# Two-layer modulated transformer: differential attention, neighbourhood attention, squared-ReLU MLPs

A Trainium2 kernel in Tile, and a series of changes to it. Each change is traced through the code, then its result is given.

The kernel runs two layers over 640 tokens in five tiles of 128: four sample tiles in the grid order of `x_rows`, and one prompt tile. Each product with a projection or MLP weight takes, per slice of K, three TensorE matmuls over a rounded high part and a low remainder, made by ScalarE and by VectorE or GpSimd, and accumulated in PSUM, whose tags are `g`, `s` and `t`. Weights pass through three `raw` slots into two `w` slots. Modulation columns after the first norm's, and gates, come from `w_ada` in generators (`ada_cols`, `ada_fma`) stepped between other work, with gates passing through the DRAM tile `gate_d`. Semaphores follow from the tracked reads and writes of tiles, so the order in which the Python code writes and reads a tile decides which data a reader gets.

## The inputs

The reference program's inputs, by name, type and shape:

~~~text
x_prompt: float32 [1, 128, 1024]
x_sample: float32 [1, 512, 1024]
cache_diff_k: float32 [1, 1, 128, 8, 128]
cache_diff_v: float32 [1, 1, 128, 8, 128]
cache_na_k: float32 [1, 1, 128, 16, 64]
cache_na_v: float32 [1, 1, 128, 16, 64]
c: float32 [1, 1024]
c_ctx: float32 [1024]
w_ada: float32 [2, 1024, 6144]
b_ada: float32 [2, 6144]
norm_mix_g: float32 [2, 1024]
norm_mlp_g: float32 [2, 1024]
w_fc1: float32 [2, 1024, 4096]
w_fc2: float32 [2, 4096, 1024]
w_qkv_diff: float32 [1, 1024, 3072]
w_o_diff: float32 [1, 1024, 1024]
q_norm_diff_g: float32 [1, 64]
k_norm_diff_g: float32 [1, 64]
lambda_q1: float32 [1, 64]
lambda_k1: float32 [1, 64]
lambda_q2: float32 [1, 64]
lambda_k2: float32 [1, 64]
subln_g: float32 [1, 128]
w_qkv_na: float32 [1, 1024, 3072]
w_o_na: float32 [1, 1024, 1024]
q_norm_na_g: float32 [1, 64]
k_norm_na_g: float32 [1, 64]
rel_bias_na: float32 [1, 16, 15, 31]
~~~

## The kernel

This version passes the check below. Parts that the changes do not touch are left out, as marked.

~~~python
import numpy as np
import concourse.bass as bass
import concourse.tile as tile
from concourse import mybir
from concourse.masks import make_identity
F32 = mybir.dt.float32
F32R = mybir.dt.float32r
AF = mybir.ActivationFunctionType
ALU = mybir.AluOpType
AX = mybir.AxisListType
PSUM = bass.MemoryType.PSUM
DRAM = bass.MemoryType.DRAM
P = 128
D = 1024
KT = D // P
NT = 5
NTOK = NT * P
HALF = NTOK // 2
ROWS = 8
NG = 8
WC = 384
FIRST = ((0, 384), (384, 384), (768, 256))
CHUNKS = ((0, 384), (384, 256), (640, 384))
NEG = -1e30
EPS = 1e-6
LAMBDA_INIT = 0.2
class Kernel:
    def __init__(self, tc, I, O):
        self.tc, self.nc, self.I, self.O = tc, tc.nc, I, O
        self.unit, self.events, self.early = 0, [], []
        self.engines = (mybir.EngineType.PE, mybir.EngineType.DVE, mybir.EngineType.Activation, mybir.EngineType.Pool)
    def split(self, hi, lo, src, eng=None):
        self.nc.scalar.activation(hi, src, AF.Copy)
        (eng or self.nc.vector).tensor_tensor(lo, src, hi.bitcast(F32), ALU.subtract)
    def at(self, delay, fn):
        self.events.append((self.unit + delay, len(self.events), fn))
    def tick(self):
        self.unit += 1
        due = sorted(e for e in self.events if e[0] <= self.unit)
        self.events = [e for e in self.events if e[0] > self.unit]
        for _, _, fn in due:
            fn()
    def load_raw(self, src):
        a, b = src.shape[1], src.shape[2]
        raw = self.wpool.tile([P, 3 * WC], F32, tag="raw", bufs=self.WRAW, name="raw")
        rv = raw[:, : a * b].rearrange("p (a b) -> p a b", a=a)
        self.nc.sync.dma_start(rv, src)
        return rv
    def load_piece(self, src, hi, lo):
        self.split(hi, lo, self.load_raw(src))
    def load_block(self, w, r0, c0, cols):
        view = w.rearrange("(k p) n -> p k n", p=P)
        wt = self.wpool.tile([P, 2, KT, WC], F32R, tag="w", bufs=2, name="w")
        for k0, k1 in ((0, 3), (3, 6), (6, 8)):
            src = view[:, r0 // P + k0 : r0 // P + k1, c0 : c0 + cols]
            self.load_piece(src, wt[:, 0, k0:k1, :cols], wt[:, 1, k0:k1, :cols])
        return lambda kt: (wt[:, 0, kt, :cols], wt[:, 1, kt, :cols])
    def block_steps(self, w, r0, c0, cols, out, eng=None, reps=1):
# ... lines 59 to 64 left out
        wt = self.wpool.tile([P, 2, KT, WC], F32R, tag="w", bufs=2, name="w")
# ... lines 66 to 70 left out
    def load_qkv(self, l, g, pool):
        view = self.I["w_qkv_diff" if l == 0 else "w_qkv_na"][0].rearrange("(k p) n -> p k n", p=P)
        raws = []
        for i in range(3):
            raws.append(self.load_raw(view[:, :, i * D + g * P : i * D + (g + 1) * P]))
            yield
        wt = self.wpool.tile([P, 2, KT, WC], F32R, tag="w", bufs=2, name="w")
        self.wqkv[g] = lambda kt: (wt[:, 0, kt], wt[:, 1, kt])
        for i in range(3):
            hi, lo = (wt[:, b, :, i * P : (i + 1) * P] for b in range(2))
            self.nc.scalar.activation(hi, raws[i], AF.Copy)
            for k in range(0, KT, 2):
                if i in pool:
                    ks = slice(k, k + 2)
                    self.nc.gpsimd.tensor_tensor(lo[:, ks], raws[i][:, ks], hi[:, ks].bitcast(F32), ALU.subtract)
                elif k == 0:
                    self.nc.vector.tensor_tensor(lo, raws[i], hi.bitcast(F32), ALU.subtract)
                yield
    def rsqrt(self, out, ss, scale):
        nc = self.nc
        n = out.shape[1]
        v = self.small.tile([P, 8], F32, tag="var", bufs=6, name="var")
        nc.vector.tensor_scalar(v[:, :n], ss, scale, EPS, ALU.mult, ALU.add)
        nc.gpsimd.tensor_tensor(out, v[:, :n], self.mhalf[:, :n], ALU.pow)
    def pin(self, mark):
        ins = self.nc.cur_bb.bb.instructions
        if mark is not None:
            last = {}
            for i in ins[mark:]:
                if i.engine not in self.engines:
                    continue
                if i.engine in last:
                    info = mybir.DependencyInfo(mybir.DependencyClass.NoSync, mybir.DependencyReason.DATA)
                    self.tc.add_manual_dep(i, last[i.engine], info, reason="order of the attention pipeline")
                last[i.engine] = i.name
        return len(ins)
    def tmp(self):
        tag, bufs, cols = self.gt
        return self.scr.tile([P, cols], F32, tag=tag, bufs=bufs, name="tmp")
    def psum_g(self, n):
        return self.psum.tile([P, 512], F32, tag="g", bufs=self.PG, name="ps_g")[:, :n]
    def product_steps(self, ps, act, t, w, k0=0, k1=KT, first=True, last=True):
        for kt in range(k0, k1):
            (ahi, alo), (bhi, blo) = act(kt, t), w(kt)
            for a, b, i in ((ahi, bhi, 0), (ahi, blo, 1), (alo, bhi, 2)):
                self.nc.tensor.matmul(ps, a, b, start=first and kt == k0 and i == 0, stop=last and kt == k1 - 1 and i == 2)
                self.tick()
                yield
    def product(self, act, t, w, n):
        ps = self.psum_g(n)
        for _ in self.product_steps(ps, act, t, w):
            pass
        return ps
    def psum_t(self):
        return self.psum.tile([P, 4, P], F32, tag="t", bufs=self.PT, name="ps_t")
    def setup(self, sp):
        nc, I, c = self.nc, self.I, self.const
        self.ab = {}
        for l in range(2):
            for w in range(2):
                ab = c.tile([P, 2, 2, 8], F32, name=f"ab{l}{w}")
                self.ab[l, w] = ab
        r1 = sp.tile([16, P], F32, name="r1")
# ... lines 134 to 136 left out
        self.ident = c.tile([P, P], F32, name="ident")
        make_identity(nc, self.ident)
        self.mhalf = c.tile([P, 8], F32, name="mhalf")
        nc.vector.memset(self.mhalf, -0.5)
        self.ones = c.tile([P, P], F32, name="ones")
        nc.vector.memset(self.ones, 1.0)
        self.cond = c.tile([P, 8, 32], F32, name="cond")
# ... lines 144 to 146 left out
        cc = sp.tile([P, 2, 8], F32, name="cc")
        nc.vector.tensor_copy(cc, pt[:, 0, 0:16].rearrange("p (c k) -> p c k", c=2))
        e = sp.tile([P, 2, 8], F32, name="e")
# ... lines 150 to 152 left out
        self.silu = c.tile([P, 2, 8], F32, name="silu")
# ... lines 154 to 156 left out
        r2 = sp.tile([32, P], F32, name="r2")
        nc.sync.dma_start(r2[0:16], I["norm_mix_g"].rearrange("l (k p) -> (l k) p", p=P))
        nc.sync.dma_start(r2[16:32], I["norm_mlp_g"].rearrange("l (k p) -> (l k) p", p=P))
        r3 = sp.tile([96, P], F32, name="r3")
        nc.sync.dma_start(r3, I["b_ada"].rearrange("l (k p) -> (l k) p", p=P))
        self.sel = c.tile([P, 2 + 2 * P], F32, name="sel")
# ... lines 163 to 167 left out
        cols = c.tile([P, 32], F32, name="cols")
        nc.vector.tensor_copy(cols, pt[:, 0, 0:32])
        self.bada = c.tile([P, 2, 48], F32, name="bada")
        nc.vector.tensor_copy(self.bada, pt[:, 1, 0:96].rearrange("p (l k) -> p l k", l=2))
        self.gains = [cols[:, 16 * w : 16 + 16 * w].rearrange("p (l k) -> p l k", l=2) for w in range(2)]
    def setup_diff(self, sp):
        nc, I, c = self.nc, self.I, self.const
        self.rope = self.hold.tile([P, 4, 2, 2, 64], F32, name="rope")
        self.gain = c.tile([P, 2, 2, 64], F32, name="gain")
        self.gsub = c.tile([P, P], F32, name="gsub")
        self.nlam = c.tile([P, 1], F32, name="nlam")
        cs = sp.tile([P, 4, 2, 64], F32, name="cs")
        nc.sync.dma_start(cs, I["rope_cs"].rearrange("t p s d -> p t s d"))
        graw = sp.tile([P, 2, 2, 64], F32, name="graw")
# ... lines 182 to 184 left out
        lq = sp.tile([P, 4, 64], F32, name="lq")
# ... lines 186 to 191 left out
        gsw = sp.tile([P, 2, 2, 2, 16], F32, name="gsw")
# ... lines 193 to 200 left out
        lp = sp.tile([P, 2, 64], F32, name="lp")
        lv = lq.rearrange("p (m s) d -> p m s d", s=2)
        nc.vector.tensor_tensor(lp, lv[:, :, 0], lv[:, :, 1], ALU.mult)
        ls = sp.tile([P, 2], F32, name="ls")
# ... lines 205 to 209 left out
    def expand_bias(self, pool):
        nc = self.nc
        rv = self.I["rel_bias_na"][0].rearrange("(a h) r c -> a (h r) c", a=2)
        rb = pool.tile([120, 2, 31], F32, name="rb")
        for a in range(2):
            nc.sync.dma_start(rb[:, a], rv[a])
        raw = pool.tile([48, 16 * 15 * 8], F32, tag="tq", bufs=1, name="ohr")[0:32, 0 : 32 * 48]
        nc.sync.dma_start(raw, self.I["pick"].rearrange("a k q -> a (k q)"))
        yield
        yield
        rt = pool.tile([32, 16, 15], F32, name="rt")
        nc.vector.memset(rt, NEG)
        pt = self.psum_t()
        for a in range(2):
            nc.tensor.transpose(pt[0:31, a, 0:120], rb[:, a], self.ident[0:120, 0:120])
        nc.vector.tensor_copy(rt[0:31].rearrange("p (a h) r -> p a (h r)", a=2), pt[0:31, 0:2, 0:120])
        rs = pool.tile([32, 2, 16, 15], F32R, name="rs")
        self.split(rs[:, 0], rs[:, 1], rt)
        oh = pool.tile([32, 32, 48], F32R, name="oh")
        nc.vector.tensor_copy(oh.rearrange("a k q -> a (k q)"), raw)
        yield
        tqd = self.dram.tile([48, 16, 4, 120], F32, name="tqd")
        for g in range(4):
            tq = pool.tile([48, 16, 15, 8], F32, tag="tq", bufs=1, name="tq")
            for k0 in range(0, 8, 2):
                pt = self.psum_t().rearrange("p a b -> p (a b)")
                for k in range(2):
                    for b in range(2):
                        w = rs[:, b].rearrange("p h r -> p (h r)")
                        nc.tensor.matmul(pt[0:48, k * 240 : k * 240 + 240], oh[:, g * 8 + k0 + k], w, start=b == 0, stop=b == 1)
                nc.vector.tensor_copy(tq[:, :, :, k0 : k0 + 2], pt[0:48, 0:480].rearrange("p (k h r) -> p h r k", k=2, h=16))
                yield
            nc.sync.dma_start(tqd[:, :, g], tq.rearrange("p h r c -> p h (r c)"))
        yield
        for r in range(ROWS):
            src = tqd.rearrange("(a c) b g x -> a (c b g) x", a=6)[:, :, (7 - r) * 8 : (7 - r) * 8 + 64]
            nc.sync.dma_start(self.ball[:, r].rearrange("a c b (g x) -> a (c b g) x", g=4), src)
            yield
    def ada_products(self, pr, ws, h):
        for j, w in enumerate(ws):
            self.nc.tensor.matmul(pr[32 * j : 32 * j + 32], self.cond[:, 4 * h + j], w, start=h == 0, stop=h == 1)
    def cols_out(self, l, vec, k0, n, pv):
        nc = self.nc
        which = vec // 3
        ks = slice(k0, k0 + n)
        bias = self.bada[:, l, vec * 8 + k0 : vec * 8 + k0 + n]
        for ci in range(2):
            dst = self.ab[l, which][:, ci, 1 - vec % 3, ks]
            if vec % 3 == 0:
                nc.vector.tensor_tensor(dst, pv[:, :, ci], bias, ALU.add)
            else:
                nc.vector.scalar_tensor_tensor(dst, pv[:, :, ci], 1.0, bias, ALU.add, ALU.add)
                nc.vector.tensor_tensor(dst, dst, self.gains[which][:, l, ks], ALU.mult)
    def to_cols(self, l, vec, c0, n, rows):
        pv = self.psum_t()[:, 0, 0 : 2 * n // P].rearrange("p (k c) -> p k c", c=2)
        for k in range(n // P):
            self.nc.tensor.matmul(pv[:, k], rows[:, k * P : (k + 1) * P], self.sel[:, 0:2], start=True, stop=True)
        self.cols_out(l, vec, c0 // P, n // P, pv)
    def ada_cols(self, jobs, pool, ahead):
        nc = self.nc
        units = [(*job, c0, kh) for job in jobs for c0 in range(0, D, 256) for kh in range(2)]
        raws = []
        def load():
            if len(raws) < len(units):
                l, vec, c0, kh = units[len(raws)]
                raw = pool.tile([P, 4, 256], F32, tag="fraw", bufs=ahead, name="fraw")
                src = self.I["w_ada"][l, kh * 512 : kh * 512 + 512, vec * D + c0 : vec * D + c0 + 256]
                nc.sync.dma_start(raw, src.rearrange("(k p) n -> p k n", p=P))
                raws.append(raw)
        for _ in range(ahead):
            load()
        yield
        for i, (l, vec, c0, kh) in enumerate(units):
            if kh == 0:
                pr = self.psum_t().rearrange("p a b -> p (a b)")[:, 0:256]
            self.ada_products(pr, [raws[i][:, k] for k in range(4)], kh)
            load()
            if kh == 1:
                rows = pool.tile([P, 256], F32, tag="ftmp", bufs=2, name="rows")
                nc.scalar.activation(rows, pr, AF.Copy)
                yield
                if vec % 3 < 2:
                    self.to_cols(l, vec, c0, 256, rows)
                else:
                    pb = self.psum_t().rearrange("p a b -> p (a b)")[0:2, 0:256]
                    nc.tensor.matmul(pb, self.sel[:, 0:2], rows, start=True, stop=True)
                    cs = slice(vec * D + c0, vec * D + c0 + 256)
                    row = pool.tile([2, 256], F32, tag="grow", bufs=2, name="grow")
                    nc.sync.dma_start(row, self.I["b_ada"][l : l + 1, cs].partition_broadcast(2))
                    nc.vector.tensor_tensor(row, pb, row, ALU.add)
                    nc.sync.dma_start(self.gate_d[l, vec // 3, :, c0 : c0 + 256], row)
            yield
    def ada_fma(self, jobs, pool, ahead, gate=None, share=False, wait=()):
        nc = self.nc
        units = [(job, kt) for job in jobs for kt in range(KT)]
        raws = []
        def load():
            (l, vec, h), kt = units[len(raws)]
            raw = pool.tile([P, 512], F32, tag="fraw", bufs=ahead + 1, name="fraw")
            nc.sync.dma_start(raw, self.I["w_ada"][l, kt * P : (kt + 1) * P, vec * D + h * 512 : vec * D + h * 512 + 512])
            raws.append(raw)
        def finish(l, vec, h, acc):
            c0 = vec * D + h * 512
            if vec % 3 < 2:
                pv = self.small.tile([P, 4, 2], F32, tag="pv", bufs=2, name="pv")
                for ci in range(2):
                    pt = self.psum_t()
                    for k in range(4):
                        nc.tensor.transpose(pt[:, k], acc[:, ci, k * P : (k + 1) * P], self.ident)
                    nc.vector.tensor_reduce(pv[:, :, ci], pt, AX.X, ALU.add)
                self.cols_out(l, vec, h * 4, 4, pv)
                return
            pb = self.psum_g(256)
            row = pool.tile([P, 512], F32, tag="ftmp", bufs=2, name="row")[:, 0:256]
            for j in range(4):
                cs = slice(j % 2 * 256, j % 2 * 256 + 256)
                src = self.I["b_ada"][l : l + 1, c0 + cs.start : c0 + cs.stop]
                nc.sync.dma_start(row[32 * j : 32 * j + 32], src.partition_broadcast(32))
                nc.tensor.matmul(pb[32 * j : 32 * j + 32], self.ones[:, 0:32], acc[:, j // 2, cs], start=True, stop=True)
            nc.vector.tensor_tensor(row, pb, row, ALU.add)
            for j in range(4):
                dst = self.gate_d[l, vec // 3, j // 2 : j // 2 + 1, h * 512 + j % 2 * 256 : h * 512 + j % 2 * 256 + 256]
                nc.sync.dma_start(dst, row[32 * j : 32 * j + 1])
            if l == 0 and h == 1:
                self.load_gate(0, gate)
        for _ in range(ahead):
            load()
        yield
        done = None
        for i, (job, kt) in enumerate(units):
            if i + ahead < len(units):
                load()
            raw = raws[i]
            s = [self.silu[:, ci, kt : kt + 1] for ci in range(2)]
            if kt == 0:
                acc = pool.tile([P, 2, 512], F32, tag="acc", bufs=2, name="acc")
                nc.vector.tensor_scalar(acc[:, 0], raw, s[0], None, ALU.mult)
                nc.scalar.activation(acc[:, 1], raw, AF.Identity, scale=s[1])
            else:
                nc.vector.scalar_tensor_tensor(acc[:, 0], raw, s[0], acc[:, 0], ALU.mult, ALU.add)
                tmp = pool.tile([P, 512], F32, tag="ftmp", bufs=2, name="ftmp")
                nc.scalar.activation(tmp, raw, AF.Identity, scale=s[1])
                (nc.vector if share and kt % 3 == 2 else nc.gpsimd).tensor_tensor(acc[:, 1], acc[:, 1], tmp, ALU.add)
            if done and kt == dict(wait).get(i // KT, 4):
                finish(*done)
            if kt == KT - 1:
                done = (*job, acc)
            yield
        finish(*done)
        yield
    def load_gate(self, l, gate):
        for ci in range(2):
            self.nc.sync.dma_start(gate[ci], self.gate_d[l, 1, ci : ci + 1].partition_broadcast(P))
    def norm(self, x, t, ab):
        nc = self.nc
        sl = slice(t * P, (t + 1) * P)
        ab = ab[:, 1 if t == 4 else 0]
        xn = self.npool.tile([P, D], F32, tag="A", bufs=2, name="xn")
        ss = self.small.tile([P, 1], F32, tag="ss", bufs=5, name="ss")
        rstd = self.small.tile([P, 1], F32, tag="rstd", bufs=5, name="rstd")
        hfs = {}
        def scale():
            self.rsqrt(rstd, ss, 1.0 / D)
            nc.vector.tensor_scalar(xn, x, rstd, None, ALU.mult)
        def affine(half):
            pt = self.psum_t()
            hf = hfs[half] = self.npool.tile([P, 4, P], F32, tag="hf", bufs=3, name="hf")
            for k in range(4):
                kt = half * 4 + k
                nc.tensor.transpose(pt[:, k], xn[:, kt * P : (kt + 1) * P], self.ident)
            for k in range(4):
                kt = half * 4 + k
                a, b = ab[:, 0, kt : kt + 1], ab[:, 1, kt : kt + 1]
                if half:
                    nc.scalar.activation(hf[:, k], pt[:, k], AF.Identity, scale=a, bias=b)
                else:
                    nc.vector.tensor_scalar(hf[:, k], pt[:, k], a, b, ALU.mult, ALU.add)
        def parts(half):
            ks = slice(half * 4, half * 4 + 4)
            self.split(self.hT[:, 0, ks, sl], self.hT[:, 1, ks, sl], hfs[half], nc.gpsimd if half else None)
        nc.scalar.activation(xn, x, AF.Square, accum_out=ss)
        self.at(9, scale)
        self.at(28, lambda: affine(0))
        self.at(32, lambda: affine(1))
        self.at(34, lambda: parts(0))
        self.at(34, lambda: parts(1))
    def x_rows(self, ap, t):
        if t == 4:
            return [(slice(0, P), ap)]
        v = ap.rearrange("(r c) d -> r c d", r=ROWS)
        return [(slice(h * 64, h * 64 + 64), v[:, 16 * t + 8 * h : 16 * t + 8 * h + 8]) for h in range(2)]
    def load_x(self, t, pool):
        x = pool.tile([P, D], F32, tag="x", bufs=5, name="x")
        src = self.I["x_prompt"][0] if t == 4 else self.I["x_sample"][0]
        for sl, v in self.x_rows(src, t):
            self.nc.sync.dma_start(x[sl], v)
        return x
    def first_norm(self, sp, mark):
# ... lines 408 to 411 left out
        def load(k):
            for _ in range(k):
                (vec, c0, n), h = units[len(raws) // 2], len(raws) % 2
                raw = sp.tile([P, 4 * WC], F32, tag="araw", bufs=7, name="araw")
                rv = raw[:, : 4 * n].rearrange("p (k n) -> p k n", n=n)
                nc.sync.dma_start(rv, view[:, 4 * h : 4 * h + 4, vec * D + c0 : vec * D + c0 + n])
                raws.append(rv)
        def modulate(i, h):
            n = units[i][2]
            if h == 0:
                prs[i] = self.psum_g(n)
            self.ada_products(prs[i], [raws[2 * i + h][:, k] for k in range(4)], h)
            if h and i:
                to_rows(i)
        def to_rows(i):
            n = units[i][2]
            rows[i] = sp.tile([P, WC], F32, tag="rows", bufs=2, name="rows")[:, :n]
            nc.scalar.activation(rows[i], prs[i], AF.Copy)
        def to_cols(i):
            vec, c0, n = units[i]
            self.to_cols(0, vec, c0, n, rows[i])
        def square(t):
            sss[t] = self.small.tile([P, 1], F32, tag="ss", bufs=5, name="ss")
            dst = xnT[:, :, t * P : (t + 1) * P]
            nc.scalar.activation(dst, xs[t].rearrange("p (k n) -> p k n", k=KT), AF.Square, accum_out=sss[t])
        def rms(t):
            rstds[t] = self.small.tile([P, 1], F32, tag="rstd", bufs=5, name="rstd")
            self.rsqrt(rstds[t], sss[t], 1.0 / D)
        def scale(t):
            nc.vector.tensor_scalar(xs[t], xs[t], rstds[t], None, ALU.mult)
        def transpose(t):
            for half in range(2):
                if half:
                    pt = self.psum.tile([P, 2, 512], F32, tag="s", bufs=self.PS, name="ps_s")[:, 0].rearrange("p (k n) -> p k n", k=4)
                else:
                    pt = self.psum_t()
                for k in range(4):
                    kt = half * 4 + k
                    nc.tensor.transpose(pt[:, k], xs[t][:, kt * P : (kt + 1) * P], self.ident)
                dst = xnT[:, half * 4 : half * 4 + 4, t * P : (t + 1) * P]
                if half:
                    nc.scalar.activation(dst, pt, AF.Copy)
                else:
                    nc.vector.tensor_copy(dst, pt)
        def apply(c):
            c0, n = FIRST[c]
            kts = range(c0 // P, (c0 + n) // P)
            def low(kt):
                nc.vector.tensor_tensor(hT[:, 1, kt], xnT[:, kt], hT[:, 0, kt].bitcast(F32), ALU.subtract)
            for kt in kts:
                for ci, cs in ((0, slice(0, 512)), (1, slice(512, NTOK))):
                    nc.vector.tensor_scalar(xnT[:, kt, cs], xnT[:, kt, cs], ab[:, ci, 0, kt : kt + 1], ab[:, ci, 1, kt : kt + 1], ALU.mult, ALU.add)
                nc.scalar.activation(hT[:, 0, kt], xnT[:, kt], AF.Copy)
                if kt > kts[0]:
                    low(kt - 1)
                yield
            low(kts[-1])
            yield
        def project(c, t):
            c0, n = FIRST[c]
            if c == 0 and t % 2 == 0:
                ps = self.psum.tile([P, 2, 512], F32, tag="s", bufs=self.PS, name="ps_s")
                self.early += [[ps[:, 0, :WC], 0], [ps[:, 1, :WC], 0]]
            self.early[t][1] = (c0 + n) // P
            for _ in self.product_steps(self.early[t][0], self.act, t, self.wqkv[0], c0 // P, (c0 + n) // P, c == 0, False):
                pass
        setup, diff = self.setup(sp), self.setup_diff(sp)
        next(setup)
        ab = self.ab[0, 0]
        load(2)
        next(setup)
        xs = [self.load_x(t, sp) for t in range(NT)]
        next(setup)
        w0 = self.load_qkv(0, 0, (1,))
        for _ in range(3):
            next(w0)
        load(5)
        xnT = sp.tile([P, KT, NTOK], F32, name="xnT")
        for t in range(NT):
            square(t)
        steps = {"W": w0, "d": diff, "s": setup, **{f"a{c}": apply(c) for c in range(len(FIRST))}}
        calls = {"m": modulate, "c": to_cols, "p": project, "r": rms, "x": scale, "t": transpose, "R": to_rows}
        for what in self.FIRST_ORDER.split():
            if what in steps:
# ... lines 496 to 501 left out
    def norm_heads(self, ps, l, t, out):
        nc, a = self.nc, self.apool
        sq = a.tile([P, 64], F32, tag="sq", bufs=1, name="sq")
        ss = self.small.tile([P, 4], F32, tag="ss4", bufs=3, name="ss4")
# ... lines 506 to 508 left out
        rs = self.small.tile([P, 4], F32, tag="rs4", bufs=3, name="rs4")
        self.rsqrt(rs, ss, 1.0 / 64)
        yield
        raw = a.tile([P, 2, 2, 64], F32, tag="rawh", bufs=2, name="rawh")
# ... lines 513 to 515 left out
        if l == 0 and t < 4:
            rp = self.rope[:, t]
            t2 = a.tile([P, 2, 2, 64], F32, tag="t2", bufs=2, name="t2")
# ... lines 519 to 530 left out
        qq = a.tile([P, 2, 2, 64], F32, tag="qq", bufs=2, name="qq")
        nc.vector.tensor_copy(qq, raw[:, 0].rearrange("p u (o d) -> p u o d", o=1).to_broadcast([P, 2, 2, 64]))
        out += [qq, self.parts(raw[:, 1], 2), raw[:, 1]]
    def parts(self, k, bufs):
        kk = self.apool.tile([P, 2, 2, 64], F32R, tag=f"kk{bufs}", bufs=bufs, name="kk")
        self.nc.vector.tensor_copy(kk[:, :, 0], k)
        self.nc.vector.tensor_tensor(kk[:, :, 1], k, kk[:, :, 0].bitcast(F32), ALU.subtract)
        return kk.bitcast(F32)
    def vtile(self, l, name):
        return self.apool.tile([P, P], F32, tag="V", bufs=self.VB[l], name=name)
    def project(self, l, g, t, hT, out):
        nc, a = self.nc, self.apool
        cs = slice(g * P, (g + 1) * P)
        def cols(ap):
            return ap[0, 0].rearrange("s h d -> s (h d)")[:, cs]
        if t == 0:
            out.update(kT=a.tile([P, 2, 768 + l * P], F32R, tag="kT", bufs=self.KB, name="kT"), V={}, Q={})
        kT, V, Q = out["kT"], out["V"], out["Q"]
        ck, cv = ("cache_diff_k", "cache_diff_v") if l == 0 else ("cache_na_k", "cache_na_v")
        if t == 0:
            kc = out["kc"] = a.tile([P, 2, 64], F32, tag="kc", bufs=1, name="kc")
# ... lines 552 to 580 left out
        Q[t] = a.tile([P, 2, 2, P], F32R, tag="qT", bufs=self.QTB, name="qT")
# ... lines 582 to 599 left out
    def scores(self, out, q, u, k):
        self.nc.tensor.matmul(out, q[:, 0, u], k, start=True, stop=False)
        self.nc.tensor.matmul(out, q[:, 1, u], k, start=False, stop=True)
    def weigh(self, po, at, Vt, vs):
        for c, v in enumerate(Vt):
            self.nc.tensor.matmul(po, at[:, c], v[:, vs], start=c == 0, stop=c == len(Vt) - 1)
# ... lines 606 to 619 left out
    def diff_step(self, g, t, p, o):
# ... lines 621 to 627 left out
        r2 = self.small.tile([P, 2], F32, tag="r2", bufs=5, name="r2")
        l2 = self.small.tile([P, 2], F32, tag="l2", bufs=4, name="l2")
        es = []
        for m in range(2):
            ps = self.psum.tile([P, 2, 512], F32, tag="s", bufs=self.PS, name="ps_s")
            e = a.tile([P, 640], F32, tag="E", bufs=self.EB, name="E")
            nm = self.small.tile([P, 1], F32, tag="nm", bufs=4, name="nm")
# ... lines 635 to 648 left out
        sc = self.small.tile([P, 1], F32, tag="sc", bufs=4, name="sc")
# ... lines 650 to 653 left out
        at = a.tile([P, nk, P], F32, tag="AT", bufs=self.ATB[0], name="AT")
# ... lines 655 to 667 left out
        ot = a.tile([P, P], F32, tag="ot", bufs=2, name="ot")
        og = a.tile([P, P], F32, tag="og", bufs=2, name="og")
        nc.scalar.activation(ot, po, AF.Identity, scale=r2[:, 0:1])
        ss = self.small.tile([P, 1], F32, tag="ss2", bufs=3, name="ss2")
        nc.scalar.activation(og, ot, AF.Square, accum_out=ss)
        rs = self.small.tile([P, 1], F32, tag="rs2", bufs=3, name="rs2")
# ... lines 674 to 677 left out
    def na_step(self, g, t, p, o):
# ... lines 679 to 695 left out
        ls = self.small.tile([P, 2], F32, tag="ls", bufs=5, name="ls")
        es = []
        psp = self.psum.tile([P, 2, 512], F32, tag="s", bufs=self.PS, name="ps_s")
        for h in range(2):
            ps = psp[:, h]
            e = a.tile([P, 448], F32, tag="E", bufs=self.EB, name="E")
            es.append(e)
            nm = self.small.tile([P, 1], F32, tag="nm", bufs=4, name="nm")
# ... lines 704 to 723 left out
        og = a.tile([P, P], F32, tag="og", bufs=2, name="og")
# ... lines 725 to 727 left out
        for h in range(2):
            at = a.tile([P, nk, P], F32, tag="AT", bufs=self.ATB[1], name="AT")
# ... lines 730 to 747 left out
        yield from self.step_out(1, g, t, og, o)
    def attention(self, l, o, fill, fma, begin, ready=None):
        nc = self.nc
        step = (self.diff_step, self.na_step)[l]
# ... lines 752 to 754 left out
        tail, self.wo, self.turned = None, [], set()
        def go(steps, m, k=1):
            for _ in range(k):
                if m in steps:
                    next(steps[m], None)
# ... lines 760 to 787 left out
            def piece():
                if j < n_seq and (pieces[0] < 3 or t == NT - 1):
                    next(loads, None)
                pieces[0] += 1
            def apart():
                if n < self.FMA:
                    next(fma, None)
                pieces[1] += 1
# ... lines 796 to 808 left out
        for _ in tail:
            pass
    def add_gated(self, x, ps, gate, t, c0, n, g0, eng=None):
        nc = self.nc
        g = gate[1 if t == 4 else 0][:, g0 : g0 + n]
        tmp = self.tmp()[:, :n]
        nc.vector.tensor_tensor(tmp, ps, g, ALU.mult)
        (eng or nc.vector).tensor_tensor(x[:, c0 : c0 + n], x[:, c0 : c0 + n], tmp, ALU.add)
    def act(self, kt, t):
        sl = slice(t * P, (t + 1) * P)
        return self.hT[:, 0, kt, sl], self.hT[:, 1, kt, sl]
    def gate_steps(self, l, c, gate):
        nc = self.nc
        c0, n = CHUNKS[c]
        for ci in range(2):
            nc.sync.dma_start(gate[ci][:, :n], self.gate_d[l, 0, ci : ci + 1, c0 : c0 + n].partition_broadcast(P))
        yield
    def o_part(self, c, t, k0, k1, gate):
        c0, n = CHUNKS[c]
        ps = self.psum_g(n)
        yield from self.product_steps(ps, self.act, t, self.wo[c], k0, k1)
        self.add_gated(self.x[t], ps, gate, t, c0, n, 0, self.nc.gpsimd)
    def out_proj(self, l, o, tp):
        nc = self.nc
        kn = NG - 2
        def load(i):
            ot = tp.tile([P, 3 * P], F32, tag="ol", bufs=2, name="ol")
            nc.sync.dma_start(ot, o[i // 2][:, i % 2 * 3 * P : (i % 2 * 3 + 3) * P])
            return ot
        def transpose(i):
            sl, ks = slice(i // 2 * P, i // 2 * P + P), slice(i % 2 * 3, i % 2 * 3 + 3)
            if l:
                ot = ols[i].rearrange("p (k n) -> p k n", k=3)
            else:
                ot = self.psum_t()[:, :3]
                for k in range(3):
                    nc.tensor.transpose(ot[:, k], ols[i][:, k * P : (k + 1) * P], self.ident)
                    yield
            self.split(self.hT[:, 0, ks, sl], self.hT[:, 1, ks, sl], ot)
        gates = [[tp.tile([P, WC], F32, tag="gate", bufs=4, name="gate") for _ in range(2)] for c in range(2)]
        gs = [self.gate_steps(l, c, gates[c]) for c in range(2)]
        ols = [load(0), load(1)]
        next(gs[0])
        yield
        yield from gs[0]
        w1 = self.block_steps(self.w_o[l], 0, *CHUNKS[1], self.wo, self.nc.gpsimd)
        for i in range(3):
            next(w1)
        for t in range(NT):
            for i in (2 * t, 2 * t + 1):
                yield from transpose(i)
                if t + 1 < NT:
                    ols.append(load(i + 2))
            yield from self.o_part(0, t, 0, kn, gates[0])
            next(w1, None)
            if t == 2:
                next(gs[1])
        yield from gs[1]
        self.gate2 = [tp.tile([P, WC], F32, tag="ol", bufs=2, name="gate") for _ in range(2)]
        g2 = self.gate_steps(l, 2, self.gate2)
        next(g2)
        for t in range(NT):
            yield from self.o_part(1, t, 0, kn, gates[1])
            if t == 1:
                yield from g2
                w2 = self.block_steps(self.w_o[l], 0, *CHUNKS[2], self.wo, self.W2E[l] and self.nc.gpsimd)
                for i in range(3):
                    next(w2)
        for c, t in ((0, 0), (0, 1), (0, 2), (1, 0), (0, 3), (0, 4), (1, 1), (1, 2), (1, 3), (1, 4)):
            while (NG - 1, t) not in self.turned:
                yield
            yield from self.o_part(c, t, kn, KT, gates[c])
            if (c, t) == (0, 4) or c == 1 and t > 1:
                for _ in range(1 if c == 0 else 1):
                    next(w2, None)
    def fc1(self, l, q, up, fill, w=None, begin=None):
        nc = self.nc
        us = []
        def half(pz, w, cs, s):
            for kt in range(KT):
                hi, lo = w(kt)
                for wp, b, first, last in ((hi, 0, True, False), (hi, 1, False, False), (lo, 0, False, True)):
                    nc.tensor.matmul(
                        pz[:, s, 0:HALF], wp[:, cs], self.hT[:, b, kt, s * HALF : (s + 1) * HALF],
                        start=first and kt == 0, stop=last and kt == KT - 1,
                    )
                    self.tick()
        for c0, n in CHUNKS:
            early = w is not None and c0 == 0
            if not early:
                w = self.load_block(self.I["w_fc1"][l], 0, q * D + c0, n)
            pzs = [self.psum.tile([P, 2, 512], F32, tag="s", bufs=self.PS, name="pz") for _ in range(2)] if early else []
            cols = [slice(i * P, (i + 1) * P) for i in range(n // P)]
            if early:
                for pz, cs in zip(pzs, cols[:2]):
                    half(pz, w, cs, 0)
                fill = begin()
            for i, cs in enumerate(cols):
                if early and i < 2:
                    pz = pzs[i]
                else:
                    pz = self.psum.tile([P, 2, 512], F32, tag="s", bufs=self.PS, name="pz")
                    half(pz, w, cs, 0)
                half(pz, w, cs, 1)
                r = self.scr.tile([P, NTOK], F32, tag="B", bufs=3, name="relu")
                u = up.tile([P, 2, NTOK], F32R, tag="u", bufs=self.UB, name="u")
                nc.scalar.activation(r.rearrange("p (s x) -> p s x", s=2), pz[:, :, 0:HALF], AF.Relu)
                nc.scalar.activation(u[:, 0], r, AF.Square)
                nc.vector.tensor_tensor(r, r, r, ALU.mult)
                nc.vector.tensor_tensor(u[:, 1], r, u[:, 0].bitcast(F32), ALU.subtract)
                us.append(u)
                for _ in range(3):
                    next(fill, None)
        return us
    def fc2(self, l, q, us, gate, fill, chunks=CHUNKS):
        act = lambda kt, t: (us[kt][:, 0, t * P : (t + 1) * P], us[kt][:, 1, t * P : (t + 1) * P])
        for c0, n in chunks:
            ww = self.load_block(self.I["w_fc2"][l], q * D, c0, n)
            for t in range(NT):
                self.add_gated(self.x[t], self.product(act, t, ww, n), gate, t, c0, n, c0)
                if l and q == 3:
                    self.store(t, c0, n)
                next(fill, None)
    def store(self, t, c0, n):
        for sl, v in self.x_rows(self.O[0][0] if t == 4 else self.O[1][0], t):
            self.nc.sync.dma_start(v[..., c0 : c0 + n], self.x[t][sl, c0 : c0 + n])
    def last_chunk(self, product, gate, g0, ab=None, before=lambda t: None, after=lambda t: None):
        c0, n = CHUNKS[-1]
        for t in range(NT):
            ps = self.psum_g(n)
            for _ in product(ps, t):
                pass
            before(t)
            self.add_gated(self.x[t], ps, gate, t, c0, n, g0)
            if ab is not None:
                self.norm(self.x[t], t, ab)
            after(t)
    WRAW = 3
    FMA = 7
    BANKS_A, BANKS_M = (2, 2, 2), (2, 2, 2)
    LEAD = 6
    FIRST_ORDER = (
# ... lines 951 to 953 left out
    START = "1 A 2 A 5 load 1 B 1 load A fma 8 fma 1 load A fma 5"
    SLOT = (
        "1 A S 2 A B 3 O 1 A S S O T 5 fma A fma fma 5 T 3 S S load load 2 load 1 T 1 T",
        "A S 1 O A fma S T 5 B load fma 3 load 1 S 1 T 2 A 1 O A 1 T 4 S 4 O 1 T load fma",
    )
    W2E = 0, 0
    TAIL = 3.1, 2.75
    WLO = (0, 1, 2), (0, 1, 2)
    KB, VB, QTB, EB, ATB, UB = 2, (15, 17), 6, 4, (2, 3), 9
    def run(self):
        tc, nc = self.tc, self.nc
        from contextlib import ExitStack
        with ExitStack() as ctx:
            self.const = ctx.enter_context(tc.tile_pool(name="const", bufs=1))
            self.small = ctx.enter_context(tc.tile_pool(name="small", bufs=2))
            self.wpool = ctx.enter_context(tc.tile_pool(name="w", bufs=2))
            self.dram = ctx.enter_context(tc.tile_pool(name="dram", bufs=1, space=DRAM))
            self.ball = self.dram.tile([6, ROWS, 8, 16, 256], F32, name="ball")
            self.gate_d = self.dram.tile([2, 2, 2, D], F32, name="gate_d")
            self.w_o = [self.I["w_o_diff"][0], self.I["w_o_na"][0]]
            def open_pool(name, side):
                cm = tc.tile_pool(name=name, bufs=1, side=side, reuse_waits="tile")
                return cm, cm.__enter__()
            def close(cm):
                cm.__exit__(None, None, None)
            def open_psum(name, banks):
                self.PG, self.PS, self.PT = banks
                cm = tc.tile_pool(name=name, bufs=1, space=PSUM, reuse_waits="tile")
                self.psum = cm.__enter__()
                return cm
            hpool = ctx.enter_context(tc.tile_pool(name="hT", bufs=1, side="left"))
            self.hT = hpool.tile([P, 2, KT, NTOK], F32R, name="hT")
            self.wqkv = {}
            cmn = cmG = gate = None
            for l in range(2):
# ... lines 989 to 998 left out
                o = self.dram.tile([NT, P, D], F32, name=f"o{l}")
                cmF, cmT = [None], [None]
                def begin():
                    if l == 0:
                        close(cmF[0])
                        xp = ctx.enter_context(tc.tile_pool(name="x", bufs=1, side="left", reuse_waits="tile"))
                        self.x = [self.load_x(t, xp) for t in range(NT)]
                    cmT[0], tp = open_pool(f"tail{l}", "left")
                    self.scr, self.gt = tp, ("gt", 2, WC)
                    return self.out_proj(l, o, tp)
                if l == 0:
                    cmF[0], fpool = open_pool("f0", "right")
                    fma = self.ada_cols([(0, 4), (0, 3), (0, 2)], fpool, 4)
                    self.attention(l, o, self.expand_bias(fpool), fma, begin)
                    close(cmB)
                    close(cmH)
                else:
                    def ready():
                        close(cmn)
                        close(cmG)
                        cmF[0], fpool = open_pool("f1", "right")
                        self.bias = [fpool.tile([P, 2, 384], F32, name=f"bias{i}") for i in range(4)]
                        for t, bt in enumerate(self.bias):
                            nc.gpsimd.memset(bt[:, :, 256:384] if t == 3 else bt[:, :, 0:P], 0.0)
                    self.attention(l, o, iter(()), iter(()), begin, ready)
# ... lines 1024 to 1034 left out
                mark = self.pin(None)
                self.last_chunk(lambda ps, t: self.product_steps(ps, self.act, t, self.wo[2]), self.gate2, 0, self.ab[l, 1], lambda t: next(steps, None))
                def early():
                    nonlocal cmG, gate
                    self.pin(mark)
                    close(cmn)
                    close(cmT[0])
                    cmG, gp = open_pool(f"g{l}", "left")
                    gate = [gp.tile([P, D], F32, name=f"gate{ci}") for ci in range(2)]
                    if l:
                        self.load_gate(1, gate)
                        return iter(())
                    cmF[0], fpool = open_pool("fm", "left")
                    jobs = [(v, vec, h) for v, vec in ((0, 5), (1, 1), (1, 0), (1, 2), (1, 4), (1, 3), (1, 5)) for h in range(2)]
                    cmF.append(self.ada_fma(jobs, fpool, 2, gate))
                    return cmF[1]
                us = self.fc1(l, 0, up, None, w1[0], early)
                f = iter(()) if l else cmF[1]
                for q in range(4):
                    if q:
                        us = self.fc1(l, q, up, f)
                    self.fc2(l, q, us, gate, f, CHUNKS if q < 3 else CHUNKS[:2])
                for _ in f:
                    pass
                act = lambda kt, t: (us[kt][:, 0, t * P : (t + 1) * P], us[kt][:, 1, t * P : (t + 1) * P])
                ww = self.load_block(self.I["w_fc2"][l], 3 * D, *CHUNKS[2])
                product = lambda ps, t: self.product_steps(ps, act, t, ww)
                if l == 0:
                    close(cmF[0])
                    cmn, self.npool = open_pool("n", "left")
                    steps = self.load_qkv(1, 0, (0, 1, 2))
                    for _ in range(3):
                        next(steps)
                    mark = self.pin(None)
                    self.last_chunk(product, gate, CHUNKS[2][0], self.ab[1, 0], lambda t: [next(steps, None) for _ in range(3)])
# ... lines 1070 to 1077 left out
_INS = [
# ... lines 1079 to 1083 left out
_OUTS = [
# ... lines 1085 to 1114 left out
def kernel(**inputs):
# ... lines 1116 to 1119 left out
    for name, a in [(n, np.ascontiguousarray(inputs[n])) for n in _INS] + list(_constants().items()):
        arrays[f"in_{name}"] = a
        I[name] = nc.dram_tensor(f"in_{name}", a.shape, mybir.dt.from_np(a.dtype), kind="ExternalInput").ap()
    O = [nc.dram_tensor(f"out_{i}", s, F32, kind="ExternalOutput").ap() for i, s in enumerate(_OUTS)]
# ... lines 1124 to 1128 left out
~~~

## The check

Each version is built for the chip and then run in the instruction-level simulator with its race detector on. The run must end, and the outputs must be finite and agree with the reference within bounds. A version can fail by a data race (a PSUM bank conflict among them), a semaphore race, a deadlock, NaN or inf, wrong values, a read of memory that it has not written, or a refusal by the build. The simulator fills memory that was never written with NaN and refuses most reads of bytes that still belong to an earlier tile. Tile gives a tile its slot at its first write; tiles of one tag take their slots in the order in which the code first writes them, while other ready work may be reordered; a deadlock over slots is found when the kernel is built.

## Change 1, to the kernel above

~~~diff
--- before.py
+++ after.py
@@ -24,6 +24,15 @@
 NEG = -1e30
 EPS = 1e-6
 LAMBDA_INIT = 0.2
+class Paced:
+    def __init__(self, steps, first, rest, span):
+        self.steps, self.first, self.rate, self.done, self.taken = steps, first, rest / span, 0.0, 0
+    def go(self, share):
+        self.done += share
+        due = min(self.done * 2, 1.0) * self.first + max(self.done - 0.5, 0.0) * self.rate
+        while self.taken < int(due + 1e-6):
+            self.taken += 1
+            next(self.steps, None)
 class Kernel:
     def __init__(self, tc, I, O):
         self.tc, self.nc, self.I, self.O = tc, tc.nc, I, O
@@ -430,6 +439,10 @@
         def to_cols(i):
             vec, c0, n = units[i]
             self.to_cols(0, vec, c0, n, rows[i])
+        def load_rows(t):
+            x = sp.tile([P, D], F32, tag="x", bufs=5, name="x")
+            nc.sync.dma_start(x, self.I["x_prompt"][0] if t == 4 else self.I["x_sample"][0, t * P : (t + 1) * P])
+            return x
         def square(t):
             sss[t] = self.small.tile([P, 1], F32, tag="ss", bufs=5, name="ss")
             dst = xnT[:, :, t * P : (t + 1) * P]
@@ -448,11 +461,18 @@
                 for k in range(4):
                     kt = half * 4 + k
                     nc.tensor.transpose(pt[:, k], xs[t][:, kt * P : (kt + 1) * P], self.ident)
-                dst = xnT[:, half * 4 : half * 4 + 4, t * P : (t + 1) * P]
-                if half:
-                    nc.scalar.activation(dst, pt, AF.Copy)
+                ks = slice(half * 4, half * 4 + 4)
+                if t == 4:
+                    pairs = [(xnT[:, ks, 4 * P :], pt)]
                 else:
-                    nc.vector.tensor_copy(dst, pt)
+                    dst = xnT[:, ks, 0 : 4 * P].rearrange("p k (a r c) -> p r k a c", a=8, r=ROWS)
+                    src = pt.rearrange("p k (r a c) -> p r k a c", r=2, a=8)
+                    pairs = [(dst[:, 2 * t + r], src[:, r]) for r in range(2)]
+                for dst, src in pairs:
+                    if half:
+                        nc.scalar.activation(dst, src, AF.Copy)
+                    else:
+                        nc.vector.tensor_copy(dst, src)
         def apply(c):
             c0, n = FIRST[c]
             kts = range(c0 // P, (c0 + n) // P)
@@ -480,7 +500,7 @@
         ab = self.ab[0, 0]
         load(2)
         next(setup)
-        xs = [self.load_x(t, sp) for t in range(NT)]
+        xs = [load_rows(t) for t in range(NT)]
         next(setup)
         w0 = self.load_qkv(0, 0, (1,))
         for _ in range(3):
@@ -913,22 +933,33 @@
                 r = self.scr.tile([P, NTOK], F32, tag="B", bufs=3, name="relu")
                 u = up.tile([P, 2, NTOK], F32R, tag="u", bufs=self.UB, name="u")
                 nc.scalar.activation(r.rearrange("p (s x) -> p s x", s=2), pz[:, :, 0:HALF], AF.Relu)
-                nc.scalar.activation(u[:, 0], r, AF.Square)
-                nc.vector.tensor_tensor(r, r, r, ALU.mult)
-                nc.vector.tensor_tensor(u[:, 1], r, u[:, 0].bitcast(F32), ALU.subtract)
+                nc.scalar.activation(r, r, AF.Square)
+                self.split(u[:, 0], u[:, 1], r)
                 us.append(u)
-                for _ in range(3):
-                    next(fill, None)
+                fill.go(1 / 16)
         return us
     def fc2(self, l, q, us, gate, fill, chunks=CHUNKS):
         act = lambda kt, t: (us[kt][:, 0, t * P : (t + 1) * P], us[kt][:, 1, t * P : (t + 1) * P])
         for c0, n in chunks:
             ww = self.load_block(self.I["w_fc2"][l], q * D, c0, n)
-            for t in range(NT):
-                self.add_gated(self.x[t], self.product(act, t, ww, n), gate, t, c0, n, c0)
-                if l and q == 3:
-                    self.store(t, c0, n)
-                next(fill, None)
+            for ts in ((0, 1), (2, 3), (4,)):
+                if len(ts) == 2:
+                    pair = self.psum.tile([P, 2, 512], F32, tag="s", bufs=self.PS, name="ps_g")
+                    ps = [pair[:, i, :n] for i in range(2)]
+                else:
+                    ps = [self.psum_g(n)]
+                late = KT - 2 if c0 == 0 and ts[0] == 0 else KT
+                for i, t in enumerate(ts):
+                    for _ in self.product_steps(ps[i], act, t, ww, 0, late, last=late == KT):
+                        pass
+                for i, t in enumerate(ts):
+                    if late < KT:
+                        for _ in self.product_steps(ps[i], act, t, ww, late, KT, first=False):
+                            pass
+                    self.add_gated(self.x[t], ps[i], gate, t, c0, n, c0, None if l else self.nc.gpsimd)
+                    if l and q == 3:
+                        self.store(t, c0, n)
+                    fill.go(n / D / NT / 2)
     def store(self, t, c0, n):
         for sl, v in self.x_rows(self.O[0][0] if t == 4 else self.O[1][0], t):
             self.nc.sync.dma_start(v[..., c0 : c0 + n], self.x[t][sl, c0 : c0 + n])
@@ -959,7 +990,7 @@
     W2E = 0, 0
     TAIL = 3.1, 2.75
     WLO = (0, 1, 2), (0, 1, 2)
-    KB, VB, QTB, EB, ATB, UB = 2, (15, 17), 6, 4, (2, 3), 9
+    KB, VB, QTB, EB, ATB, UB = 2, (15, 17), 6, 4, (2, 3), 8
     def run(self):
         tc, nc = self.tc, self.nc
         from contextlib import ExitStack
@@ -1043,18 +1074,18 @@
                     gate = [gp.tile([P, D], F32, name=f"gate{ci}") for ci in range(2)]
                     if l:
                         self.load_gate(1, gate)
-                        return iter(())
+                        return Paced(iter(()), 0, 0, 1)
                     cmF[0], fpool = open_pool("fm", "left")
                     jobs = [(v, vec, h) for v, vec in ((0, 5), (1, 1), (1, 0), (1, 2), (1, 4), (1, 3), (1, 5)) for h in range(2)]
-                    cmF.append(self.ada_fma(jobs, fpool, 2, gate))
+                    cmF.append(Paced(self.ada_fma(jobs, fpool, 4, gate), 24, 8 * len(jobs) - 21, 3.3))
                     return cmF[1]
                 us = self.fc1(l, 0, up, None, w1[0], early)
-                f = iter(()) if l else cmF[1]
+                f = Paced(iter(()), 0, 0, 1) if l else cmF[1]
                 for q in range(4):
                     if q:
                         us = self.fc1(l, q, up, f)
                     self.fc2(l, q, us, gate, f, CHUNKS if q < 3 else CHUNKS[:2])
-                for _ in f:
+                for _ in f.steps:
                     pass
                 act = lambda kt, t: (us[kt][:, 0, t * P : (t + 1) * P], us[kt][:, 1, t * P : (t + 1) * P])
                 ww = self.load_block(self.I["w_fc2"][l], 3 * D, *CHUNKS[2])
~~~

The change loads first-norm tokens as contiguous rows and permutes them after transposing, paces the MLP's background steps with `Paced`, pairs `fc2` tiles in `s` PSUM, and resizes buffers. Two things are to be checked: whether each transposed row lands in the `xnT` column of its `x_rows` token, and whether `fill.go` advances `ada_fma` far enough that `load_gate` fills `gate` before `fc2` reads it.

`load_rows(t)` puts token 128t + p on partition p. A grid row has 64 tokens, so p = 64r + 8a + c is row 2t + r, column 8a + c. `x_rows` gives that token the `xnT` column 64a + 8(2t + r) + c. The view `"p k (a r c) -> p r k a c"` at `dst[:, 2 * t + r]` addresses that same column, filled from `src[:, r]` at 64r + 8a + c. `scale` works per token, so row order does not matter to it, and all five `square(t)` calls, which use `xnT` as scratch, stand before the `FIRST_ORDER` loop.

`fc1` handles 3 + 2 + 3 columns, each with `fill.go(1 / 16)`, so `done` is 0.5 and `due` is 24 when `fc2` starts. The first `next` of `ada_fma` only loads, so the 24th runs unit 22. `finish` takes job (0, 5, 0) at unit 12 and job (0, 5, 1) at unit 20, where it calls `load_gate(0, gate)`. Both halves of `gate_d[0, 1]` and the load into `gate` therefore precede the first `add_gated` of `fc2` in the code, and tracked dependencies hold them in that order.

Verdict: it passes the check.

Result: the version passed the check.

## Change 2, to the kernel above

This one passes the check and is taken as given; a later change starts from it.

~~~diff
--- before.py
+++ after.py
@@ -248,6 +248,18 @@
     def ada_products(self, pr, ws, h):
         for j, w in enumerate(ws):
             self.nc.tensor.matmul(pr[32 * j : 32 * j + 32], self.cond[:, 4 * h + j], w, start=h == 0, stop=h == 1)
+    def ada_rows(self, l, c0, n):
+        nc = self.nc
+        view = self.I["w_ada"][l].rearrange("(k p) n -> p k n", p=P)
+        cuts = ((0, 3), (3, 6), (6, 8))
+        raws = [self.load_raw(view[:, k0:k1, c0 : c0 + n]) for k0, k1 in cuts]
+        pr = self.psum_g(n)
+        yield pr
+        raws = [raw[:, k] for (k0, k1), raw in zip(cuts, raws) for k in range(k1 - k0)]
+        for h in range(2):
+            self.ada_products(pr, raws[4 * h : 4 * h + 4], h)
+            for _ in range(6):
+                yield
     def cols_out(self, l, vec, k0, n, pv):
         nc = self.nc
         which = vec // 3
~~~

## Change 3, on top of change 2

~~~diff
--- before.py
+++ after.py
@@ -956,7 +956,7 @@
                 self.norm(self.x[t], t, ab)
             after(t)
     WRAW = 3
-    FMA = 7
+    FMA = 0
     BANKS_A, BANKS_M = (2, 2, 2), (2, 2, 2)
     LEAD = 6
     FIRST_ORDER = (
@@ -969,7 +969,7 @@
         "A S 1 O A fma S T 5 B load fma 3 load 1 S 1 T 2 A 1 O A 1 T 4 S 4 O 1 T load fma",
     )
     W2E = 0, 0
-    TAIL = 3.1, 2.75
+    TAIL = 3.75, 2.75
     WLO = (0, 1, 2), (0, 1, 2)
     KB, VB, QTB, EB, ATB, UB = 2, (15, 17), 6, 4, (2, 3), 9
     def run(self):
@@ -1020,7 +1020,7 @@
                     return self.out_proj(l, o, tp)
                 if l == 0:
                     cmF[0], fpool = open_pool("f0", "right")
-                    fma = self.ada_cols([(0, 4), (0, 3), (0, 2)], fpool, 4)
+                    fma = self.ada_cols([(0, 4), (0, 3)], fpool, 4)
                     self.attention(l, o, self.expand_bias(fpool), fma, begin)
                     close(cmB)
                     close(cmH)
~~~

The change removes the job `(0, 2)` from the `ada_cols` list, sets `FMA` to 0 and raises layer 0's `TAIL` to 3.75. Two things are to be checked: whether `ada_cols` runs to its end before `begin` closes pool `f0`, and whether every part of `gate_d` that `gate_steps` reads for layer 0 has been written.

With two jobs, `ada_cols` has 2 × 4 × 2 = 16 units and 1 + 8 + 16 = 25 yields, in place of 37, and `if n < self.FMA:` steps it only for n below 0. How far it gets has no bearing on `gate_d`: jobs (0, 4) and (0, 3) have `vec % 3` of 1 and 0, so every unit with `kh == 1` takes `self.to_cols(l, vec, c0, 256, rows)`, even when it runs to its end.

`gate_d` has two writers. The `else` branch of `ada_cols` needs `vec % 3` equal to 2, which only the removed job (0, 2) had. `finish` in `ada_fma` writes for (0, 5), (1, 2) and (1, 5), that is `gate_d[0, 1]`, `gate_d[1, 0]` and `gate_d[1, 1]`. No writer is left for `gate_d[0, 0]`.

`out_proj` for layer 0 runs `next(gs[0])` before its first yield. That issues the DMA from `self.gate_d[l, 0, ci : ci + 1, c0 : c0 + n].partition_broadcast(P)` with l = 0 and n = 384. The body of `gate_steps` does not use `ada_rows`, so this source is its only gate, and all of it is memory that was never written.

Verdict: it produces NaN or inf.

Result: the version produced NaN or inf.

~~~text
NonfiniteError: gate_d_67 has 49152 nan elements, 100%
~~~

## Change 4, on top of change 1

~~~diff
--- before.py
+++ after.py
@@ -500,7 +500,7 @@
         ab = self.ab[0, 0]
         load(2)
         next(setup)
-        xs = [load_rows(t) for t in range(NT)]
+        xs = [self.load_x(t, sp) for t in range(NT)]
         next(setup)
         w0 = self.load_qkv(0, 0, (1,))
         for _ in range(3):
~~~

The change fills `xs` in `first_norm` through `load_x` instead of `load_rows`, and leaves the rest of the function as it was. Two things are to be checked: whether the DMAs of `load_x` write every row of each `x` tile that `square` reads, and whether the row order in `xs` is the one that the rearranged copies in `transpose` assume.

For t < 4, `load_x` issues two DMAs, to `x[0:64]` and `x[64:128]`, each from 8 rows by 8 columns of the grid with all 1024 features. For t = 4 one DMA fills all 128 rows. So `square` reads only written data, and its sum is per token, right in any row order.

Under `load_x`, partition p = 64h + 8r + c of tile t is grid row r, column 16t + 8h + c. Its `x_rows` column in `xnT` is 64(2t + h) + 8r + c. The copies in `transpose` instead take p as row 2t + p // 64 and column p % 64, so they put it at 64r + 8(2t + h) + c. For t = 0, p = 8 is token 64, which belongs in column 8 but goes to column 64, the place of token 8.

Row index and 8-column block are thus exchanged: only the 64 tokens where both agree stay in place, and 448 sample tokens move. `self.rope[:, t]`, `self.x` and `store` keep the `x_rows` order, so attention results are added to the wrong tokens' residuals. The prompt tile uses `xnT[:, ks, 4 * P :]` without permutation, so its own columns stay right and the sample output goes wrong.

Verdict: it gives wrong values.

Result: the version gave wrong values.

~~~text
output 0 (1, 128, 1024): relative error 7.226e-05 (under 2e-2 is asked for); farthest at (0, 51, 474): -53.452552795410156 for -53.348602294921875
output 1 (1, 512, 1024): relative error 1.128e+00 (under 2e-2 is asked for); farthest at (0, 485, 777): 102.7706069946289 for -68.78301239013672
output 2 (1, 1, 128, 8, 128): relative error 5.369e-07 (under 2e-2 is asked for); farthest at (0, 0, 76, 6, 93): 3.0394246578216553 for 3.0394344329833984
output 3 (1, 1, 128, 8, 128): relative error 5.708e-07 (under 2e-2 is asked for); farthest at (0, 0, 55, 3, 22): -10.63369369506836 for -10.63368034362793
output 4 (1, 1, 128, 16, 64): relative error 4.904e-06 (under 2e-2 is asked for); farthest at (0, 0, 98, 7, 23): -13.487349510192871 for -13.488524436950684
[cut]
~~~
